# A change to a kernel

A Trainium2 kernel in raw Bass. Each change is traced through the code before it is run; then its result is given, and at the end why.

## The inputs

From the reference program:

~~~python
D_MODEL = 1024
BATCH = 1
SEQ = 256
DEPTH = 1
N_META = 16
CONV_WIDTH = 3
D_CONV = D_MODEL
CONV_GROUPS = 16
SB_HEAD_DIM = 64
SB_HEADS = 16
D_ATTN = SB_HEADS * SB_HEAD_DIM
N_BRANCH = 2
D_IN = 3 * D_CONV + 3 * D_ATTN + N_BRANCH * D_MODEL
D_FF = 2816
Q_BLOCK = 128
RMS_EPS = 1e-6
DEPTH_2 = 2
SSD_WIDTH = D_MODEL
SSD_HEAD_DIM = 64
SSD_HEADS = SSD_WIDTH // SSD_HEAD_DIM
SSD_GROUPS = 2
SSD_HEADS_PER_GROUP = SSD_HEADS // SSD_GROUPS
SSD_STATE = 64
SSD_CONV = 4
SSD_CHUNK = 128
SSD_CONV_DIM = SSD_WIDTH + 2 * SSD_GROUPS * SSD_STATE
GLA_HEADS = 8
GLA_VALUE_WIDTH = D_MODEL
GLA_KEY_WIDTH = D_MODEL // 2
GLA_HEAD_K = GLA_KEY_WIDTH // GLA_HEADS
GLA_HEAD_V = GLA_VALUE_WIDTH // GLA_HEADS
GLA_GATE_RANK = 16
GLA_GATE_NORMALIZER = 16.0
GLA_CHUNK = 64
EVEN_SPLITS = (SSD_WIDTH, SSD_CONV_DIM, SSD_HEADS, GLA_KEY_WIDTH, GLA_KEY_WIDTH, GLA_VALUE_WIDTH, GLA_GATE_RANK, GLA_VALUE_WIDTH)
EVEN_IN_WIDTH = sum(EVEN_SPLITS)
MOBA_HEADS = 16
MOBA_HEAD_DIM = 64
def setup_inputs(seed=0):
    out = dict(first_inputs(seed))
    for name, value in second_inputs(seed + 1).items():
        if name != "x":
            out[name + "_2"] = value
    return out
def setup_inputs(seed=0):
    import zlib
    import numpy as np
    out = dict(_drawn_inputs(seed))
    spreads = {}
    factors = {'b_gate': 7.532,
     'even_norm_2': 3.858,
     'even_conv_b_2': 6.131,
     'even_ssd_norm_2': 7.505,
     'even_gate_b_2': 5.795,
     'even_gla_norm_2': 8.0,
     'odd_norm_2': 8.0,
     'final_norm_2': 20.306,
     'even_d_skip_2': 22.345}
    for name, (base, spread) in spreads.items():
        noise = np.random.default_rng([zlib.crc32(name.encode()), seed]).standard_normal(out[name].shape)
        drawn = base * np.exp(spread * noise) if base else spread * noise
        out[name] = jnp.asarray(drawn.astype(out[name].dtype))
    for name, factor in factors.items():
        out[name] = (out[name] * factor).astype(out[name].dtype)
    return out
~~~

## The kernel

This version passes the check below. Parts that the changes do not touch are left out, as marked.

~~~python
from contextlib import ExitStack
import numpy as np
import concourse.bass as bass
from concourse import mybir
F32 = mybir.dt.float32
F32R = mybir.dt.float32r
I32 = mybir.dt.int32
ALU = mybir.AluOpType
ACT = mybir.ActivationFunctionType
AX_X = mybir.AxisListType.X
P = 128
D = 1024
KT = D // P
META = 16
L = 256
T = META + L
TA = META - 2
TC = TA - 2
NA = T - TA
# ... lines 20 to 23 left out
E_Z, E_XS, E_B, E_C, E_DT, E_Q, E_K, E_V, E_LR, E_G = 0, 1024, 2048, 2176, 2304, 2320, 2832, 3344, 4368, 4384
# ... lines 25 to 29 left out
def tiles_of_stream():
    out = []
    def w(stage, i, name, col, k=KT, k0=0):
        out.append((stage, i, [(name, kt, col) for kt in range(k0, k0 + k)], 1))
    def x(stage, i, name, col, n, wide):
        out.append((stage, i, [(name, kt, col + c * P) for kt in range(KT) for c in range(wide)], n))
    for i in range(KT):
        w("k", i, "w_in", 4096 + i * P)
    for i in range(2):
        x("v", i, "w_in", 5120 + i * 512, 3, 4)
    for i in range(KT):
        w("q", i, "w_in", 3072 + i * P)
        w("c", i, "w_in", 1024 + i * P)
        w("h", i, "w_in", 2048 + i * P)
        w("b", i, "w_in", i * P)
    for i in range(0, KT, 2):
        for j in (i, i + 1):
            w("gc", j, "w_in", 6144 + j * P)
            w("ga", j, "w_in", 7168 + j * P)
            w("pc", j, "w_proj_conv", j * P)
        for j in (i, i + 1):
            w("pa", j, "w_proj_attn", j * P)
    for i in range(KT):
        w("wo", i, "w_out", i * P)
    for i in range(FT):
        w("fu", i, "w_up_gate", i * P)
        w("fg", i, "w_up_gate", FF + i * P)
    for i in range(KT):
        w("fd", i, "w_down", i * P, FT)
# ... lines 59 to 73 stand in the diff
        w("eo1", i, "even_w_out_2", i * P)
    for i in range(KT):
        w("eo2", i, "even_w_out_2", i * P, k0=KT)
    for i in range(KT):
        w("mk", i, "odd_w_in_2", 1024 + i * P)
    for i in range(2):
        x("mv", i, "odd_w_in_2", 2048 + i * 512, 2, 4)
    for i in range(KT + MZ_LAG):
        if i < KT:
            w("mq", i, "odd_w_in_2", i * P)
        if i >= MZ_LAG:
            w("mz", i - MZ_LAG, "odd_w_in_2", 3072 + (i - MZ_LAG) * P)
    for i in range(KT):
        w("mo", i, "odd_w_out_2", i * P)
    return out
BPC = 8
CW = BPC * P
STREAM = tiles_of_stream()
FIRST_BLOCK, FIRST_OUT = {}, {}
_b = _o = 0
for _s, _i, _blocks, _n in STREAM:
    FIRST_BLOCK[_s, _i], FIRST_OUT[_s, _i] = _b, _o
    _b += len(_blocks)
# ... lines 97 to 100 left out
BLOCKS_OF = {(s, i): len(b) for s, i, b, n in STREAM}
OUTS_OF = {(s, i): n for s, i, b, n in STREAM}
# ... lines 103 to 114 left out
for _s, _i, _blocks, _n in STREAM:
# ... lines 116 to 120 left out
def build(nc, xT, params, weights, masks, gate_w2, out, scratch):
    with ExitStack() as ctx:
# ... lines 123 to 125 left out
        def S(name):
            if name not in sems:
                sems[name] = ctx.enter_context(nc.semaphore(name))
            return sems[name]
# ... lines 130 to 144 left out
        arena = sb("arena", ARENA)
# ... lines 146 to 150 left out
        xhi, xlo, H = v3(xhi_t[:], KT), v3(xlo_t[:], KT), v3(h_t[:], KT)
# ... lines 152 to 207 left out
        zs = A5(2, L)
        gs = A5(4, L)
# ... lines 210 to 228 left out
        eg = A10(2, L)
# ... lines 230 to 257 left out
            def sig(self, ins, name, k=1):
                ins.then_inc(S(name), k)
                self.n[name] = self.n.get(name, 0) + k
                self.last = (name, self.n[name])
                return ins
            def step(self, ins):
                return self.sig(ins, self.own)
            def settle(self):
                if self.last:
                    self.eng.wait_ge(S(self.last[0]), self.last[1])
# ... lines 268 to 272 left out
        for s_, i_, b_, n_ in STREAM:
            f = FIRST_BLOCK[s_, i_]
            for j in range(len(b_)):
                if (f + j) % BPC == BPC - 1:
                    if j == len(b_) - 1:
                        freed[(f + j) // BPC] = ("out_ready", FIRST_OUT[s_, i_] + n_)
                    elif n_ > 1:
                        parts += 1
                        freed[(f + j) // BPC] = ("chunk_read", parts)
                    else:
                        parts += 1
                        freed[(f + j) // BPC] = ("chunk_read", parts)
        def chunk_of(tile):
            f = FIRST_BLOCK[tile]
            return [c for c in range(f // BPC, (f + BLOCKS_OF[tile]) // BPC + 1)
                    if f <= c * BPC + BPC - 1 < f + BLOCKS_OF[tile]]
        taken = {}
        cnt = {}
        for s_, i_, b_, n_ in STREAM:
            name = {"gc": "gate_raw", "ga": "gate_raw", "pc": "conv_merged", "pa": "att_merged", "wo": "mout_ready",
                    "fd": "mout_ready", "fu": "u_ready", "fg": "ffn_y", "es": "small_ready", "ez": "z_half",
                    "eg": "z_half", "ev": "v_taken", "eb": "conv_in",
                    "ec": "conv_in", "ex": "conv_in", "eo1": "eo1_taken", "eo2": "h_ready", "mo": "h_ready", "mz": "mz_half"}.get(s_, "out_taken")
            for o in range(n_):
                if name == "h_ready" and s_ == "eo2" and i_ == 0:
# ... lines 298 to 304 stand in the diff
        @block.sync
        def _(sp_):
            half = KT // 2 * T
            for c in range(NCHUNKS):
                if c < 2:
                    sp_.dma_start(h_t[:, c * half:(c + 1) * half], xT[:, c * half:(c + 1) * half]).then_inc(
                        S(f"load_x{c}"), 16)
                if c >= RAW:
                    sp_.wait_ge(S("lo_ready"), c - RAW + 1)
                s = c % RAW
                sp_.dma_start(raw[:, s * CW:(s + 1) * CW], weights[c]).then_inc(S(f"raw{s}"), 16)
            for i in OUT_ORDER[0::2]:
                sp_.wait_ge(S("final"), OUT_ORDER.index(i) + 1)
                sp_.dma_start(out[:, i, :], mout[:, i, 0:L]).then_inc(S("stored"), 16)
            sp_.wait_ge(S("stored"), 16 * KT)
        @block.gpsimd
        def _(pool):
            g = Steps(pool, "pool_step")
            g.sig(nc.gpsimd.memset(keysT[:, :, T:3 * P], 0.0), "zeroed")
            g.sig(nc.gpsimd.memset(vals[:, 2, :], 0.0), "zeroed")
            def add_normed(first, t0):
                for kt in range(1, KT):
                    pool.wait_ge(S("normed"), first + kt + 1)
# ... lines 328 to 364 left out
            def gla_products(p):
# ... lines 366 to 373 left out
                for e in range(2):
                    rows = slice(64 * e, 64 * e + 64)
                    g.settle()
                    g.step(nc.gpsimd.tensor_tensor(qg[rows, k, e, :], eg[rows, k, :], e_q[rows, k, :], ALU.mult))
# ... lines 378 to 408 left out
        def _(act):
# ... lines 410 to 427 left out
            def feed(tile):
                for _ in chunk_of(tile):
                    split_hi()
# ... lines 431 to 440 left out
            def inverse_rms(dst, width, total, nth, src=None, cols=None):
                act.wait_ge(S("sums_ready"), nth)
                src = bank(SSB)[:, 0:width] if src is None else src
                a.step(A(dst, src, ACT.Ln, scale=1.0 / total, bias=epsb))
                a.settle()
                a.sig(A(dst, dst, ACT.Exp, scale=-0.5), "rms_ready")
# ... lines 447 to 495 left out
            for i in range(0, KT, 2):
                for j in (i, i + 1):
                    for k, s_ in enumerate(("gc", "ga")):
                        if (s_, j) != ("gc", 0):
                            feed((s_, j))
# ... lines 501 to 542 left out
            def tap(tile, ct, dst):
                n = CONVS.index(tile)
                act.wait_ge(S("conv_in"), n + 1)
                a.sig(A(dst, scr2[:, n % 2, 0:L], ACT.Identity, scale=pcol("even_conv", ct),
                        bias=pcol("even_conv_b", ct)), "conv_tap")
            def gate_logs(n):
# ... lines 549 to 551 left out
                for k in range(2):
                    b_ = bank(4)[:, L * k:L * k + L]
                    a.step(A(gtmp[:, k, :], b_, ACT.Abs, bias=pcol("gate_b", 2 * n + k), scale=-1.0))
                for k in range(2):
                    b_ = bank(4)[:, L * k:L * k + L]
                    a.step(A(grel[:, k, :], b_, ACT.Relu, bias=pcol("gate_b", 2 * n + k), scale=-1.0))
# ... lines 558 to 561 left out
            def half_tanh(tile, src):
                if tile in CONVS:
                    act.wait_ge(S("xconv"), CONVS.index(tile) + 1)
                else:
                    act.wait_ge(S("z_half"), taken[FIRST_OUT[tile]][1])
                a.sig(A(th[:, HALF[tile] % 2, :], src, ACT.Tanh), "z_tanh")
            def spread(u):
                act.dma_start(bc, scratch[2 * u:2 * u + 2, :].rearrange("(o h) t -> o h t", o=1)
                              .partition_broadcast(P)).then_inc(S("spread"), 16)
            feed(("es", 0))
            feed(("eb", 0))
            act.wait_ge(S("small_ready"), 1)
            a.step(A(small1[0:16, :], sm[0:16, :], ACT.Abs, bias=pcol("dt_bias")[0:16]))
            a.step(A(small2[0:16, :], sm[0:16, :], ACT.Relu, bias=pcol("dt_bias")[0:16]))
            a.step(A(acol[0:16, 0:1], pcol("a_log")[0:16], ACT.Exp))
            act.wait_ge(S("act_step"), a.n["act_step"] - 2)
            a.step(A(small1[0:16, :], small1[0:16, :], ACT.Exp, scale=-1.0))
            a.settle()
            a.sig(A(small1[0:16, :], small1[0:16, :], ACT.Ln, bias=one[0:16]), "dt_ln")
            feed(("ec", 0))
            tap(("eb", 0), 8, bT)
            gate_logs(0)
            act.wait_ge(S("acs_ready"), 1)
            act.dma_start(scratch, acs[0:16, :]).then_inc(S("bc_out"), 16)
# ... lines 586 to 605 stand in the diff
                need(act, "y_ready", u - 1)
                for h in (2 * u, 2 * u + 1):
                    for t in range(2):
                        w_ = slice(0, L) if t == 0 else slice(L, CC)
                        a.step(A(dec[:, h % 4, w_], bc[:, h % 2, P * t:L], ACT.Relu,
                                 bias=tkc[:, t, LR_ROW + h:LR_ROW + h + 1], scale=-1.0))
                done = a.n["act_step"]
                for n, h in enumerate((2 * u, 2 * u + 1)):
                    act.wait_ge(S("act_step"), done - 2 + 2 * n)
                    a.sig(A(dec[:, h % 4, :], dec[:, h % 4, :], ACT.Exp, scale=-1.0), "decay_exp")
                if u + 1 < KT:
                    spread(u + 1)
            def take_values(p):
                need(act, "gla_o", p - 1)
                for o in range(2):
                    n = FIRST_OUT["ev", p] + o
                    act.wait_ge(S("out_ready"), n + 1)
                    a.sig(A(vb[:, p % 2, o, :], bank(BANK_OF[n])[:, 0:L], ACT.Copy, scale=rcol[:, o:o + 1]), "v_taken")
            def take_keys(p):
                act.wait_ge(S("klT_ready"), p + 1)
                need(act, "kv_ready", p - 1)
                a.sig(A(klt[:, p % 2].rearrange("p a b -> p (a b)"), bank(6)[:, 0:L], ACT.Copy), "klt_ready")
            def ssd_high(u):
# ... lines 629 to 632 left out
            def gla_exps(p):
# ... lines 634 to 641 left out
                a.sig(A(eg[:, k, :], gcs[:, p, :], ACT.Exp, scale=-1.0 / 16), "gla_exp")
# ... lines 643 to 645 left out
            def gla_rms(p):
                exp_and_ln()
                act.wait_ge(S("gla_sums"), p + 1)
                need(act, "gla_og", 2 * p)
                a.settle()
                a.step(A(orv, bank(4), ACT.Ln, scale=1.0 / P, bias=epsb))
                a.settle()
                a.sig(A(orv, orv, ACT.Exp, scale=-0.5), "gla_rms")
            def gla_high(p):
                for h in (2 * p, 2 * p + 1):
                    act.wait_ge(S("gla_og"), h + 1)
                    a.sig(A(ehi[:, KT + h, :], gs[:, h % 4, :], ACT.Copy), "go_hi")
            feed(("ev", 0))
            decays(0)
            for p in range(4):
                u = 2 * p
                if p:
                    feed(("eq", p))
                    feed(("ek", p))
                    gla_squares(p - 1)
                gla_exps(p)
                if p:
                    feed(("ev", p))
# ... lines 669 to 679 stand in the diff
                ssd_high(u)
                if p < 3:
                    feed(("ex", u + 2))
                    tap(("ex", u + 2), u + 2, xs[:, u + 2, :])
                    half_tanh(("ex", u + 2), xs[:, u + 2, :])
                if p == 0:
                    gate_logs(1)
                feed(("ez", u + 1))
                half_tanh(("ez", u + 1), zs[:, 1, :])
                if p < 3:
                    decays(u + 2)
                feed(("eg", u + 1))
                half_tanh(("eg", u + 1), gs[:, (u + 1) % 4, :])
                ssd_high(u + 1)
                if p < 3:
                    feed(("ex", u + 3))
                    tap(("ex", u + 3), u + 3, xs[:, u + 3, :])
                    half_tanh(("ex", u + 3), xs[:, u + 3, :])
            gla_squares(3)
            exp_and_ln()
            feed(("eo1", 0))
            inverse_rms(rpost[:, 0:L], L, D, 6)
            gla_rms(3)
# ... lines 703 to 715 left out
            def soft_exp(j):
                for h in (2 * j, 2 * j + 1):
                    act.wait_ge(S("m_max"), h + 1)
                    q, s_ = h % 4, mst[:, h % 4, :]
                    a.step(A(pr[:, q, 0:P], pr[:, q, 0:P], ACT.Exp, scale=-1.0, bias=s_[:, 0:1],
                             accum_out=s_[:, 2:3]))
                    a.sig(A(pr[:, q, P:CC], pr[:, q, P:CC], ACT.Exp, scale=-1.0, bias=s_[:, 1:2],
                            accum_out=s_[:, 3:4]), "m_exp")
# ... lines 724 to 760 left out
        def _(dve):
            d = Steps(dve, "dve_step")
            V = nc.vector
            nxt = [0]
            TT, STT, TS = V.tensor_tensor, V.scalar_tensor_tensor, V.tensor_scalar
# ... lines 766 to 774 left out
            def feed(tile):
                for _ in chunk_of(tile):
                    split_lo()
            def result(tile, o=0, width=NA):
                n = FIRST_OUT[tile] + o
                dve.wait_ge(S("out_ready"), n + 1)
                return bank(BANK_OF[n])[:, 0:width]
            def x_low_of(kt, gain, t0, base):
                dve.wait_ge(S("x_hi"), base + kt + 1)
                d.sig(STT(out=xlo[:, kt, t0:T], in0=H[:, kt, t0:T], scalar=pcol(gain, kt),
# ... lines 785 to 795 left out
            for i in range(KT):
                r = result(("k", i), 0, T)
# ... lines 798 to 805 left out
            for i in range(2):
# ... lines 807 to 809 left out
                for o in range(3):
                    n = P if o < 2 else T - L
                    r = result(("v", i), o, 512)
# ... lines 813 to 815 left out
            def fail(h):
# ... lines 817 to 819 left out
                d.step(STT(out=fz[:, h % 2, :], in0=bank(4 + h % 2)[:, 0:ZC], scalar=0.0, in1=sp[:, h % 2, :],
# ... lines 821 to 823 left out
            def log_weight(h):
                dve.wait_ge(S("loga_ready"), h + 1)
                d.settle()
                d.sig(STT(out=fz[:, h % 2, :], in0=bank(4 + h % 2)[:, 0:ZC], scalar=0.0, in1=mask("stick_neg"),
# ... lines 828 to 836 left out
            for p in range(KT):
                r = result(("q", p), 0, NA)
                need(dve, "z_ready", p - 1)
                d.sig(STT(out=qpair[:, p % 2, TA:T], in0=r, scalar=0.125, in1=rinv[:, TA:T],
# ... lines 841 to 845 left out
                r = result(("c", p), 0, T - TC)
# ... lines 847 to 849 left out
                r = result(("h", p), 0, T - TC)
# ... lines 851 to 859 left out
                for j in (1, 2):
                    d.settle()
                    d.step(STT(out=c_, in0=ch[:, TC + j:T - 2 + j], scalar=pcol("conv_mix", KT * j + p), in1=c_,
# ... lines 863 to 866 left out
                r = result(("b", p), 0, NA)
# ... lines 868 to 876 left out
            def gate_raw(s, i, j):
                r = result((s, i), 0, NA)
# ... lines 879 to 881 left out
            def conv_branch(i):
                r = result(("pc", i), 0, NA)
# ... lines 884 to 890 left out
            for i in range(0, KT, 2):
# ... lines 892 to 898 left out
                for j in (i, i + 1):
                    r = result(("pa", j), 0, NA)
# ... lines 901 to 911 left out
            def out_tiles(stage, t0, base):
                for i in range(KT):
                    for _ in chunk_of((stage, i))[:-1]:
                        split_lo()
                    r = result((stage, i), 0, T - t0)
# ... lines 917 to 921 left out
            def post_norm(nth, gain_post, gain_pre, base, t0):
                dve.wait_ge(S("rms_ready"), nth)
                d.settle()
                def low(kt):
                    dve.wait_ge(S("x_hi"), base + kt + 1)
                    d.sig(STT(out=xlo[:, kt, t0:T], in0=H[:, kt, t0:T], scalar=pcol(gain_pre, kt),
                              in1=xhi[:, kt, t0:T].bitcast(F32), op0=ALU.mult, op1=ALU.subtract), "x_split")
                for kt in range(KT):
                    m = mout[:, kt, t0:T]
                    d.sig(STT(out=m, in0=m, scalar=pcol(gain_post, kt), in1=rpost[:, t0:T], op0=ALU.mult, op1=ALU.mult),
# ... lines 932 to 943 left out
            for i in range(FT):
                u, c_ = fu[:, i % 2, :], fcv[:, i % 2, :]
                r = result(("fu", i), 0, NA)
# ... lines 947 to 951 left out
                for j in (1, 2):
                    d.settle()
                    ins = STT(out=c_, in0=u[:, j:L + j], scalar=pcol("conv_ffn", FT * j + i), in1=c_,
                              op0=ALU.mult, op1=ALU.add)
                    d.sig(ins, "u_conv") if j == 2 else d.step(ins)
                r = result(("fg", i), 0, L)
# ... lines 958 to 968 left out
            dve.wait_ge(S("rms_ready"), 5)
            rL = rinv[:, META:T]
            r = result(("es", 0), 0, L)
            d.sig(TT(sm, r, rL, ALU.mult), "small_ready")
            feed(("es", 0))
            def conv_in(tile):
                r = result(tile, 0, L)
                d.settle()
                d.sig(TT(scr2[:, CONVS.index(tile) % 2, 3:3 + L], r, rL, ALU.mult), "conv_in")
            def conv_rest(tile, ct, dst):
                n = CONVS.index(tile)
                dve.wait_ge(S("conv_tap"), n + 1)
                for j in (1, 2, 3):
                    d.settle()
                    ins = STT(out=dst, in0=scr2[:, n % 2, j:L + j], scalar=pcol("even_conv", 10 * j + ct), in1=dst,
                              op0=ALU.mult, op1=ALU.add)
                    d.sig(ins, "xconv") if j == 3 else d.step(ins)
            def convolve(tile, ct, dst):
                conv_in(tile)
                feed(tile)
                conv_rest(tile, ct, dst)
            def z_full(tile, dst, src=None, name="dve_step", rows=slice(0, P)):
                src = dst if src is None else src
# ... lines 992 to 997 stand in the diff
                    d.sig(V.tensor_tensor_scan(gcs[:, 2 * n + k, :], mask("restart"), gtmp[:, k, :], 0.0, ALU.mult,
                                               ALU.add), "decay_sum")
            conv_in(("eb", 0))
            feed(("eb", 0))
            conv_in(("ec", 0))
            dve.wait_ge(S("dt_ln"), 1)
            d.step(TT(scans[0:16, :], small2[0:16, :], small1[0:16, :], ALU.add))
            d.step(TS(acol[0:16, 1:2], acol[0:16, 0:1], -1.0, None, ALU.mult))
            d.settle()
            d.step(TS(small2[0:16, :], scans[0:16, :], acol[0:16, 1:2], None, ALU.mult))
            d.settle()
            d.sig(V.tensor_tensor_scan(acs[0:16, :], mask("ones")[0:16, 0:L], small2[0:16, :], 0.0, ALU.mult, ALU.add),
                  "acs_ready")
            d.settle()
            d.sig(V.tensor_copy(scans[LR_ROW:LR_ROW + 16, :], acs[0:16, :]), "scans_ready")
            feed(("ec", 0))
# ... lines 1014 to 1027 stand in the diff
                need(dve, "gla_qk", p - 1)
                d.sig(STT(out=e_q[:, p % 2, :], in0=r, scalar=0.125, in1=rL, op0=ALU.mult, op1=ALU.mult), "out_taken")
            def take_keys(p):
                r = result(("ek", p), 0, L)
                d.sig(TT(e_k[:, p % 2, :], r, rL, ALU.mult), "out_taken")
            take_queries(0)
# ... lines 1034 to 1049 stand in the diff
                dtv = tkc[:, :, 2 * u:2 * u + 2].unsqueeze(3).to_broadcast([P, 2, 2, 64])
                d.sig(TT(xd.rearrange("p t (h c) -> p t h c", c=64),
                         bank(5)[:, 0:L].rearrange("p (t h c) -> p t h c", t=2, c=64), dtv, ALU.mult), "xd_ready")
            def ssd_y(u):
                dve.wait_ge(S("y_ready"), u + 1)
                d.sig(STT(out=xs[:, u, :], in0=xs[:, u, :], scalar=pcol("d_skip", u), in1=bank(5)[:, 0:L],
                          op0=ALU.mult, op1=ALU.add), "ssd_y")
            def gate_y(u):
                d.settle()
                d.sig(TT(xs[:, u, :], xs[:, u, :], zs[:, u % 2, :], ALU.mult), "yz_ready")
            def ssd_low(u):
                dve.wait_ge(S("ye_hi"), u + 1)
                d.sig(STT(out=elo[:, u, :], in0=xs[:, u, :], scalar=pcol("ssd_norm", u),
                          in1=ehi[:, u, :].bitcast(F32), op0=ALU.mult, op1=ALU.subtract), "ye_split")
            def gla_scores(p):
                dve.wait_ge(S("sc_ready"), p + 1)
                for t in range(2):
                    ins = V.copy_predicated(sc[:, t, :], mask("chunk").bitcast(I32), bank(6)[:, L * t:L * t + L])
                    d.sig(ins, "sc_taken") if t else d.step(ins)
            def gla_states(p):
                dve.wait_ge(S("kv_ready"), p + 1)
                kv = [bank((6, 4)[n % 2])[:, P * n:P * n + P] for n in range(3)]
                d.step(V.tensor_copy(st[:, 0, :], kv[0]))
                for n in (1, 2):
                    d.settle()
                    ins = STT(out=st[:, n, :], in0=st[:, n - 1, :], scalar=eg[:, p % 2, 64 * n + 63:64 * n + 64],
                              in1=kv[n], op0=ALU.mult, op1=ALU.add)
                    d.sig(ins, "st_ready") if n == 2 else d.step(ins)
            def gla_norm(p):
                dve.wait_ge(S("gla_rms"), p + 1)
                for hh in range(2):
                    w_ = slice(L * hh, L * hh + L)
                    ins = STT(out=orv[:, w_], in0=bank(6)[:, w_], scalar=pcol("gla_norm"), in1=orv[:, w_],
                              op0=ALU.mult, op1=ALU.mult)
                    d.sig(ins, "gla_on") if hh else d.step(ins)
                d.settle()
                for hh in range(2):
                    g_ = gs[:, (2 * p + hh) % 4, :]
                    d.sig(TT(g_, g_, orv[:, L * hh:L * hh + L], ALU.mult), "gla_og")
            def gla_low(p):
                for h in (2 * p, 2 * p + 1):
                    dve.wait_ge(S("go_hi"), h + 1)
                    d.sig(TT(elo[:, KT + h, :], gs[:, h % 4, :], ehi[:, KT + h, :].bitcast(F32), ALU.subtract),
                          "go_split")
            dve.wait_ge(S("tkc_ready"), 1)
            for p in range(4):
                u = 2 * p
                if p:
                    take_queries(p)
                    gla_states(p - 1)
                    feed(("eq", p))
                    z_full(("ex", u + 1), xs[:, u + 1, :], name="xsilu")
                    ssd_args(u)
                    take_keys(p)
                    feed(("ek", p))
                else:
                    ssd_args(0)
# ... lines 1107 to 1130 stand in the diff
                    conv_rest(("ex", u + 2), u + 2, xs[:, u + 2, :])
                z_half(("ez", u + 1), zs[:, 1, :])
                feed(("ez", u + 1))
                ssd_low(u)
                if p < 3:
                    z_full(("ex", u + 2), xs[:, u + 2, :], name="xsilu")
                z_half(("eg", u + 1), gs[:, (u + 1) % 4, :])
                ssd_y(u + 1)
                if p:
                    gla_scores(p)
                feed(("eg", u + 1))
                z_full(("ez", u + 1), zs[:, 1, :])
                gate_y(u + 1)
                z_full(("eg", u + 1), gs[:, (u + 1) % 4, :])
                ssd_low(u + 1)
                if p == 0:
                    decay_sums(1)
                    gla_scores(0)
                if p < 3:
                    convolve(("ex", u + 3), u + 3, xs[:, u + 3, :])
            gla_states(3)
            def residual(stage, then):
                for i in range(KT):
                    r = result((stage, i), 0, L)
# ... lines 1155 to 1162 left out
            for i in range(KT):
                r = result(("eo1", i), 0, L)
                t_ = zs[:, i % 2, :]
# ... lines 1166 to 1177 left out
            for i in range(KT):
                r = result(("mk", i), 0, L)
                d.sig(TT(mkT[:, i, :], r, rL, ALU.mult), "out_taken")
# ... lines 1181 to 1185 left out
            for i in range(2):
# ... lines 1187 to 1189 left out
                for o in range(2):
                    r = result(("mv", i), o, 512)
                    d.sig(TS(mval[:, o, 512 * i:512 * i + 512], r, rcol[:, o:o + 1], None, ALU.mult), "out_taken")
                split_lo()
            def scores_max(j):
                dve.wait_ge(S("s_ready"), j + 1)
                for h in (2 * j, 2 * j + 1):
                    s_, t_ = pr[:, h % 4, :], mst[:, h % 4, :]
                    b_ = bank(4 + 2 * (j % 2) + h % 2)
                    for t in range(2):
                        w_ = slice(0, P) if t == 0 else slice(P, CC)
                        ins = V.tensor_tensor_reduce(out=s_[:, w_], in0=b_[:, w_], in1=mask("causal_neg")[:, w_],
# ... lines 1202 to 1204 left out
            def normalise(j):
# ... lines 1206 to 1210 left out
                for h in (2 * j, 2 * j + 1):
                    s_, t_ = pr[:, h % 4, :], mst[:, h % 4, :]
                    for t in range(2):
                        w_ = slice(0, P) if t == 0 else slice(P, CC)
                        ins = TS(s_[:, w_], s_[:, w_], t_[:, 6 + t:7 + t], None, ALU.mult)
# ... lines 1216 to 1223 left out
            for i in range(KT + 1):
                if i >= 1:
                    scores_max(i - 1)
                if i < KT:
                    r = result(("mq", i), 0, L)
                    need(dve, "s_ready", i - 1)
                    d.sig(STT(out=mqp[:, i % 2, :], in0=r, scalar=0.125, in1=rL, op0=ALU.mult, op1=ALU.mult),
# ... lines 1231 to 1236 left out
                if i >= MZ_LAG:
                    j = i - MZ_LAG
                    r = result(("mz", j), 0, L)
                    d.settle()
                    d.sig(STT(out=mz[:, j % 2, :], in0=r, scalar=0.5, in1=rL, op0=ALU.mult, op1=ALU.mult), "mz_half")
# ... lines 1242 to 1244 left out
                if i >= MZ_LAG:
                    dve.wait_ge(S("mz_tanh"), j + 1)
                    d.step(STT(out=mzs[:, j % 4, :], in0=mzs[:, j % 4, :], scalar=1.0, in1=mz[:, j % 2, :],
# ... lines 1248 to 1254 left out
            d.sig(STT(out=mout[:, KT - 1, 0:L], in0=H[:, KT - 1, META:T], scalar=pcol("final_norm", KT - 1), in1=rL,
                      op0=ALU.mult, op1=ALU.mult), "final")
            for i in range(KT - 1):
                d.sig(TT(mout[:, i, 0:L], mout[:, i, 0:L], rL, ALU.mult), "final")
        @block.tensor
        def _(pe):
# ... lines 1261 to 1267 left out
            def project(tile, hi, lo, a, b, ready=None, toks=None):
                f, nb, no = FIRST_BLOCK[tile], BLOCKS_OF[tile], FIRST_OUT[tile]
                for o in range(OUTS_OF[tile]):
                    bank_free(no + o)
                step = 1 if toks is None else nb // KT
                for j in range(0, nb, step):
                    c, kt = (f + j) // BPC, j // step
                    at = (c % RING) * CW + ((f + j) % BPC) * P
                    if (f + j) % BPC == 0 or j == 0:
                        pe.wait_ge(S("lo_ready"), c + 1)
                    if ready is not None:
                        ready(kt)
                    first, last = j == 0, j + step >= nb
                    outs = [None] if toks is None else toks
                    for o, tok in enumerate(outs):
                        for n, (w_, x_) in enumerate(((whi, hi), (whi, lo), (wlo, hi))):
                            wt = w_[:, at:at + step * P]
                            s0, s1 = first and n == 0, last and n == 2
                            if tok is None:
                                ins = mm(bank(BANK_OF[no])[:, 0:b - a], wt, x_[:, kt, a:b], start=s0, stop=s1)
                            else:
                                t0, t1 = tok
                                ins = mm(bank(BANK_OF[no + o])[0:t1 - t0, 0:step * P], x_[:, kt, t0:t1], wt,
                                         start=s0, stop=s1)
                        if last:
                            ins.then_inc(S("out_ready"), 1)
                    if (f + j + step) % BPC == 0 and not last:
                        ins.then_inc(S("chunk_read"), 1)
            def project_together(tiles, hi, lo, spans, ready, after=None):
                for tile in tiles:
                    bank_free(FIRST_OUT[tile])
                for kt in range(KT):
                    ready(kt)
                    for tile, (a, b) in zip(tiles, spans):
# ... lines 1302 to 1307 left out
                        for n, (w_, x_) in enumerate(((whi, hi), (whi, lo), (wlo, hi))):
# ... lines 1309 to 1321 left out
            def rinv_by_token(starts, nth):
                pe.wait_ge(S("rms_ready"), nth)
                for n, (t0, t1) in enumerate(starts):
# ... lines 1325 to 1327 left out
            toksL = [(META, META + P), (META + P, T)]
# ... lines 1329 to 1334 left out
            for i in range(2):
                project(("v", i), xhi, xlo, 0, T, toks=toks3)
            def scores(p):
                pe.wait_ge(S("out_taken"), Q_TAKEN[p])
                need(pe, "loga_taken", 2 * p)
                for n, (c0, k0, t0) in enumerate(SEG):
# ... lines 1341 to 1357 left out
            def attend(p):
                pe.wait_ge(S("a_ready"), 2 * p + 2)
                need(pe, "att_split", p - 1)
                for n, (c0, k0, t0) in enumerate(SEG):
# ... lines 1362 to 1406 left out
                    S("sums_ready"), 1)
            for i in range(KT):
                project(("wo", i), yhi[:, MERGED], ylo[:, MERGED], 0, NA,
                        (lambda kt: pe.wait_ge(S("merged_split"), kt + 1)) if i == 0 else None)
            out_sums(1, KT, TA)
            project_together([("fu", 0), ("fg", 0), ("fu", 1)], xhi, xlo, [(TA, T), (META, T), (TA, T)], x_ready(KT))
            sums(2 * KT, TA, T, 3)
            project(("fg", 1), xhi, xlo, META, T)
            for i in range(2, FT):
                project(("fu", i), xhi, xlo, TA, T)
                project(("fg", i), xhi, xlo, META, T)
            for i in range(KT):
                project(("fd", i), fhi, flo, 0, L,
                        (lambda kt: pe.wait_ge(S("ffn_split"), kt + 1)) if i == 0 else None)
            out_sums(2, 3 * KT, META)
            project_together([("es", 0), ("eb", 0), ("ec", 0)], xhi, xlo, [(META, T)] * 3, x_ready(2 * KT))
            sums(4 * KT, META, T, 5)
            def low_ranks(n):
                for k in range(2):
                    i = 2 * n + k
                    ins = mm(bank(4)[:, L * k:L * k + L], gw2[:, P * i:P * i + P], sm, start=True, stop=True)
                ins.then_inc(S("lowrank"), 1)
            project(("ex", 0), xhi, xlo, META, T)
# ... lines 1430 to 1435 stand in the diff
            pe.wait_ge(S("scans_ready"), 1)
            for t in range(2):
# ... lines 1438 to 1444 stand in the diff
                for t in range(2):
# ... lines 1446 to 1451 stand in the diff
                for t in range(2):
                    ins = tr(bank(5)[:, P * t:P * t + P], xs[:, u, P * t:P * t + P], ident)
                ins.then_inc(S("xT_ready"), 1)
            def ssd_heads(u):
                pe.wait_ge(S("xd_ready"), u + 1)
                for h in (2 * u, 2 * u + 1):
                    pe.wait_ge(S("m_ready"), h + 1)
                    rows = slice(64 * (h % 2), 64 * (h % 2) + 64)
                    for t in range(2):
                        ins = mm(bank(5)[rows, P * t:L], xd[:, t, rows], dec[:, h % 4, (0, L)[t]:(L, CC)[t]],
                                 start=t == 0, stop=t == 1, skip_group_check=True)
                ins.then_inc(S("y_ready"), 1)
            def ssd_sums():
                pe.wait_ge(S("sum_part"), KT - 1)
                mm(bank(SSB)[:, 0:L], ones, sqacc, start=True, stop=True).then_inc(S("sums_ready"), 1)
            def turn_keys(p):
                pe.wait_ge(S("gla_kl"), p + 1)
                need(pe, "gla_on", p)
                for t in range(2):
                    ins = tr(bank(6)[:, P * t:P * t + P], kb[:, p % 2, P * t:P * t + P], ident)
                ins.then_inc(S("klT_ready"), 1)
            def gla_scores(p):
                pe.wait_ge(S("gla_qk"), p + 1)
# ... lines 1475 to 1492 left out
            def gla_out(p):
                pe.wait_ge(S("st_ready"), p + 1)
                ob = bank(6).rearrange("p (e t) -> p e t", e=2)
                for t in range(2):
                    for e in range(2):
                        mm(ob[:, e, P * t:P * t + P], vb[:, p % 2, t, P * e:P * e + P], sc[:, t, P * e:P * e + P],
                           start=t == 0 and e == 0, stop=False, skip_group_check=True)
                for n in (1, 2, 3):
                    ins = mm(ob[:, :, 64 * n:64 * n + 64], st[:, n - 1, :], qg[:, p % 2, :, 64 * n:64 * n + 64],
                             start=False, stop=n == 3, skip_group_check=True)
                ins.then_inc(S("gla_o"), 1)
            def gla_sums(p):
                pe.wait_ge(S("gla_sq"), p + 1)
                mm(bank(4), ones, osq, start=True, stop=True).then_inc(S("gla_sums"), 1)
            pe.wait_ge(S("tkc_ready"), 1)
            for p in range(4):
                u = 2 * p
                if p:
                    project(("eq", p), xhi, xlo, META, T)
                    turn_x(u)
                    gla_kv(p - 1)
                    project(("ek", p), xhi, xlo, META, T)
                    gla_out(p - 1)
# ... lines 1516 to 1536 stand in the diff
                gla_scores(p)
                if p < 3:
                    project(("ex", u + 3), xhi, xlo, META, T)
            gla_kv(3)
            def ssd_out(i):
                project(("eo1", i), ehi, elo, 0, L,
                        (lambda kt: pe.wait_ge(S("ye_split"), kt + 1)) if i == 0 else None)
            ssd_out(0)
            ssd_sums()
            gla_out(3)
            ssd_out(1)
            gla_sums(3)
            for i in range(2, KT):
                ssd_out(i)
            for i in range(KT):
                project(("eo2", i), ehi[:, KT:], elo[:, KT:], 0, L,
                        (lambda kt: pe.wait_ge(S("go_split"), kt + 1)) if i == 0 else None)
            project(("mk", 0), xhi, xlo, META, T, x_ready(3 * KT))
            out_sums(3, 5 * KT, META)
            for i in range(1, KT):
                project(("mk", i), xhi, xlo, META, T)
            rinv_by_token(toksL, 7).then_inc(S("rinv_T"), 1)
            for i in range(2):
                project(("mv", i), xhi, xlo, META, T, toks=toksL)
# ... lines 1561 to 1578 left out
            def m_attend(j):
                pe.wait_ge(S("p_taken"), 2 * j + 2)
                b_ = bank(4 + 2 * (j % 2))
                for t, (c0, c1) in enumerate(((0, L), (L, CC))):
                    for e in range(2):
                        h, rows = 2 * j + e, slice(64 * e, 64 * e + 64)
                        ins = mm(b_[rows, P * t:L], mval[:, t, 64 * h:64 * h + 64], prT[:, e, c0:c1],
# ... lines 1586 to 1640 left out
def kernel(**inputs):
# ... lines 1642 to 1644 left out
    mats = {k: f[k][0] for k in ("w_in", "w_proj_conv", "w_proj_attn", "w_out", "w_up_gate", "w_down", "even_w_in_2",
                                 "even_w_out_2", "odd_w_in_2", "odd_w_out_2")}
    small = np.zeros((D, P), np.float32)
    small[:, 0:16] = mats["even_w_in_2"][:, E_DT:E_DT + 16]
    small[:, LR_ROW:LR_ROW + 16] = mats["even_w_in_2"][:, E_LR:E_LR + 16]
# ... lines 1650 to 1652 left out
    for _, _, blocks, _ in STREAM:
# ... lines 1654 to 1683 left out
~~~

## The check

Each version is built for the chip and then run in the instruction-level simulator with its race detector on. The run must end, and the outputs must be finite and agree with the reference within bounds. A version can fail by a data race, a semaphore race, a deadlock, NaN or inf, wrong values, a read of memory that it has not written, or a refusal by the build. The simulator fills memory that was never written with NaN and refuses most reads of bytes that still belong to an earlier tile.

## Change 1, to the kernel above

~~~diff
--- before.py
+++ after.py
@@ -59,15 +59,18 @@
     w("es", 0, "small", 0)
     w("eb", 0, "even_w_in_2", E_B)
     w("ec", 0, "even_w_in_2", E_C)
-    for i in (0, 1):
-        w("ex", i, "even_w_in_2", E_XS + i * P)
+    w("ex", 0, "even_w_in_2", E_XS)
+    w("ez", 0, "even_w_in_2", E_Z)
+    w("eg", 0, "even_w_in_2", E_G)
+    w("ex", 1, "even_w_in_2", E_XS + P)
     for p in range(4):
         w("eq", p, "even_w_in_2", E_Q + p * P)
         w("ek", p, "even_w_in_2", E_K + p * P)
         x("ev", p, "even_w_in_2", E_V + p * 256, 2, 2)
         for u in (2 * p, 2 * p + 1):
-            w("ez", u, "even_w_in_2", E_Z + u * P)
-            w("eg", u, "even_w_in_2", E_G + u * P)
+            if u:
+                w("ez", u, "even_w_in_2", E_Z + u * P)
+                w("eg", u, "even_w_in_2", E_G + u * P)
             if u + 2 < KT:
                 w("ex", u + 2, "even_w_in_2", E_XS + (u + 2) * P)
     for i in range(KT):
@@ -298,7 +301,9 @@
                     cnt[name] = 2 * KT
                 cnt[name] = cnt.get(name, 0) + 1
                 taken[FIRST_OUT[s_, i_] + o] = (name, cnt[name])
-        HALF = {t: n for n, t in enumerate((s_, i_) for s_, i_, b_, n_ in STREAM if s_ in ("eb", "ec", "ex", "ez", "eg"))}
+        FIRST_HALVES = [("eb", 0), ("ec", 0), ("ez", 0), ("ex", 0), ("eg", 0), ("ex", 1)]
+        HALVES = [(s_, i_) for s_, i_, b_, n_ in STREAM if s_ in ("eb", "ec", "ex", "ez", "eg")]
+        HALF = {t: n for n, t in enumerate(FIRST_HALVES + [t for t in HALVES if t not in FIRST_HALVES])}
         CONVS = [t for t in HALF if t[0] in ("eb", "ec", "ex")]
         K_TAKEN = [taken[FIRST_OUT["ek", p]][1] for p in range(4)]
         OUT_ORDER = [KT - 1] + list(range(KT - 1))
@@ -586,20 +591,26 @@
             feed(("ex", 0))
             tap(("ec", 0), 9, cvo)
             half_tanh(("eb", 0), bT)
-            feed(("ex", 1))
+            feed(("ez", 0))
             tap(("ex", 0), 0, xs[:, 0, :])
             half_tanh(("ec", 0), cvo)
+            feed(("eg", 0))
             act.wait_ge(S("bc_out"), 16)
             spread(0)
-            feed(("eq", 0))
+            act.wait_ge(S("xsilu"), 1)
+            half_tanh(("ez", 0), zs[:, 0, :])
+            feed(("ex", 1))
             tap(("ex", 1), 1, xs[:, 1, :])
             half_tanh(("ex", 0), xs[:, 0, :])
+            feed(("eq", 0))
+            half_tanh(("eg", 0), gs[:, 0, :])
             feed(("ek", 0))
             act.wait_ge(S("rinv_T"), 2)
             a.step(A(rcol[:, 0:1], bank(6)[:, 0:1], ACT.Copy))
             a.step(A(rcol[:, 1:2], bank(6)[:, P:P + 1], ACT.Copy))
             a.sig(A(tkc, bank(6)[:, 256:512].rearrange("p (a b) -> p a b", a=2), ACT.Copy), "tkc_ready")
             a.settle()
+            act.wait_ge(S("xsilu"), 3)
             half_tanh(("ex", 1), xs[:, 1, :])
             def decays(u):
                 act.wait_ge(S("spread"), 16 * (u + 1))
@@ -669,11 +680,13 @@
                 take_values(p)
                 if p:
                     gla_rms(p - 1)
-                feed(("ez", u))
-                half_tanh(("ez", u), zs[:, 0, :])
+                if p:
+                    feed(("ez", u))
+                    half_tanh(("ez", u), zs[:, 0, :])
                 decays(u + 1)
-                feed(("eg", u))
-                half_tanh(("eg", u), gs[:, u % 4, :])
+                if p:
+                    feed(("eg", u))
+                    half_tanh(("eg", u), gs[:, u % 4, :])
                 if p:
                     gla_high(p - 1)
                 take_keys(p)
@@ -992,6 +1005,10 @@
                 n = HALF[tile]
                 dve.wait_ge(S("z_tanh"), n + 1)
                 d.sig(STT(out=dst, in0=th[rows, n % 2, :], scalar=1.0, in1=src, op0=ALU.add, op1=ALU.mult), name)
+            def z_half(tile, dst):
+                r = result(tile, 0, L)
+                d.settle()
+                d.sig(STT(out=dst, in0=r, scalar=0.5, in1=rL, op0=ALU.mult, op1=ALU.mult), "z_half")
             def decay_sums(n):
                 dve.wait_ge(S("gate_sp"), n + 1)
                 for k in range(2):
@@ -1014,14 +1031,19 @@
             conv_rest(("eb", 0), 8, bT)
             conv_in(("ex", 0))
             feed(("ex", 0))
+            z_half(("ez", 0), zs[:, 0, :])
+            feed(("ez", 0))
             conv_rest(("ec", 0), 9, cvo)
             z_full(("eb", 0), bT, name="xsilu")
+            z_half(("eg", 0), gs[:, 0, :])
+            feed(("eg", 0))
             conv_in(("ex", 1))
             feed(("ex", 1))
             decay_sums(0)
             for g_ in range(2):
                 r = slice(64 * g_, 64 * g_ + 64)
                 z_full(("ec", 0), cT[r, g_, :], cvo[r], "xsilu" if g_ else "dve_step", r)
+            z_full(("ez", 0), zs[:, 0, :])
             conv_rest(("ex", 0), 0, xs[:, 0, :])
             def take_queries(p):
                 r = result(("eq", p), 0, L)
@@ -1034,16 +1056,13 @@
             feed(("eq", 0))
             conv_rest(("ex", 1), 1, xs[:, 1, :])
             z_full(("ex", 0), xs[:, 0, :], name="xsilu")
+            z_full(("eg", 0), gs[:, 0, :])
             take_keys(0)
             feed(("ek", 0))
             z_full(("ex", 1), xs[:, 1, :], name="xsilu")
             for g_ in range(2):
                 dve.wait_ge(S("cb_ready"), g_ + 1)
                 d.sig(TT(cb[:, g_, :], bank(4 + g_)[:, 0:CC], mask("causal"), ALU.mult), "cb_taken")
-            def z_half(tile, dst):
-                r = result(tile, 0, L)
-                d.settle()
-                d.sig(STT(out=dst, in0=r, scalar=0.5, in1=rL, op0=ALU.mult, op1=ALU.mult), "z_half")
             def ssd_args(u):
                 dve.wait_ge(S("xT_ready"), u + 1)
                 d.settle()
@@ -1107,24 +1126,21 @@
                 feed(("ev", p))
                 if p:
                     ssd_y(u)
-                z_half(("ez", u), zs[:, 0, :])
-                if p:
+                    z_half(("ez", u), zs[:, 0, :])
                     gla_norm(p - 1)
-                feed(("ez", u))
-                if p:
+                    feed(("ez", u))
                     ssd_args(u + 1)
-                z_half(("eg", u), gs[:, u % 4, :])
-                feed(("eg", u))
-                if p == 0:
-                    ssd_y(0)
-                z_full(("ez", u), zs[:, 0, :])
-                gate_y(u)
-                z_full(("eg", u), gs[:, u % 4, :])
-                if p:
+                    z_half(("eg", u), gs[:, u % 4, :])
+                    feed(("eg", u))
+                    z_full(("ez", u), zs[:, 0, :])
+                    gate_y(u)
+                    z_full(("eg", u), gs[:, u % 4, :])
                     gla_low(p - 1)
                 if p < 3:
                     conv_in(("ex", u + 2))
                 if p == 0:
+                    ssd_y(0)
+                    gate_y(0)
                     ssd_args(1)
                 if p < 3:
                     feed(("ex", u + 2))
@@ -1430,6 +1446,8 @@
             pe.wait_ge(S("load_gate"), 16)
             pe.wait_ge(S("small_ready"), 1)
             low_ranks(0)
+            project(("ez", 0), xhi, xlo, META, T)
+            project(("eg", 0), xhi, xlo, META, T)
             project(("ex", 1), xhi, xlo, META, T)
             project(("eq", 0), xhi, xlo, META, T)
             rinv_by_token(toksL, 5)
@@ -1438,7 +1456,6 @@
                 ins = tr(bank(6)[:, 256 + P * t:256 + P * t + P], scans[:, P * t:P * t + P], ident)
             ins.then_inc(S("rinv_T"), 1)
             project(("ek", 0), xhi, xlo, META, T)
-            project(("ev", 0), xhi, xlo, META, T, toks=toksL)
             pe.wait_ge(S("xsilu"), 2)
             pe.wait_ge(S("gate_ln"), 1)
             for g_ in range(2):
@@ -1446,6 +1463,7 @@
                     ins = mm(bank(4 + g_)[:, (0, L)[t]:(L, CC)[t]], bT[:, P * t:P * t + P], cT[:, g_, P * t:L],
                              start=t == 0, stop=t == 1, skip_group_check=True)
                 ins.then_inc(S("cb_ready"), 1)
+            project(("ev", 0), xhi, xlo, META, T, toks=toksL)
             def turn_x(u):
                 pe.wait_ge(S("xsilu"), 2 + u + 1)
                 need(pe, "ssd_y", u)
@@ -1516,21 +1534,19 @@
                     project(("ev", p), xhi, xlo, META, T, toks=toksL)
                     ssd_heads(u)
                     gla_sums(p - 1)
-                project(("ez", u), xhi, xlo, META, T)
-                if p:
+                    project(("ez", u), xhi, xlo, META, T)
                     turn_x(u + 1)
+                    project(("eg", u), xhi, xlo, META, T)
                 else:
                     pe.wait_ge(S("cb_taken"), 2)
                     turn_x(0)
-                project(("eg", u), xhi, xlo, META, T)
-                if p == 0:
+                    project(("ex", 2), xhi, xlo, META, T)
                     ssd_heads(0)
                     low_ranks(1)
+                    turn_x(1)
                 turn_keys(p)
-                if p < 3:
+                if 0 < p < 3:
                     project(("ex", u + 2), xhi, xlo, META, T)
-                if p == 0:
-                    turn_x(1)
                 project(("ez", u + 1), xhi, xlo, META, T)
                 ssd_heads(u + 1)
                 project(("eg", u + 1), xhi, xlo, META, T)
~~~

### Trace

1. Hunks in order.
- STREAM: the start becomes es, eb, ec, ex0, ez0, eg0, ex1, eq0, ek0, ev0, ex2, ez1, eg1, ex3. Chunk numbers, output numbers and bank assignment follow from it.
- HALF: starts eb0=0, ec0=1, ez0=2, ex0=3, eg0=4, ex1=5. It indexes `th` and the `z_tanh` counts.
- ACT prelude: feeds and tanhs of ez0 and eg0 move up, with new waits `xsilu`>=1 and >=3. The ACT loop drops both for p=0.
- DVE: `z_half` is defined earlier. ez0 and eg0 are halved and completed in the prelude, and the p=0 body is reordered.
- PE: ez0 and eg0 are projected before ex1, and the cb products go before ev0. In p=0, ex2 precedes `ssd_heads(0)` and `turn_x(1)` precedes `turn_keys`.

2. Do feeds and projections follow the stream? ACT feeds es, eb, ec, ex0, ez0, eg0, ex1, eq0, ek0, ev0, then ex2, ez1, eg1, ex3. DVE feeds in the same order. PE projects ex0, ez0, eg0, ex1, eq0, ek0, ev0, ex2, then ez1, eg1, ex3 (`if 0 < p < 3` prevents a second ex2). The number of feeds equals the number of chunks: the p=0 feeds removed from the loop reappear in the prelude. For p>=1 the order is ez, eg, ex(u+2), as in STREAM.

3. Do the counts in `taken` still match? `z_half` gives ez0=1, eg0=2, ez1=3; DVE emits them in that order. `conv_in` gives eb 1, ec 2, ex0 3, ex1 4, ex2 5, which DVE also follows. `out_taken` for eq0 then ek0 keeps its order. CONVS filters HALF to eb, ec, ex0, ex1, ex2, so the `scr2` slots are 0,1,0,1,0. The write of ex0 follows `conv_rest(eb)`, and that of ex1 follows `conv_rest(ec)`. Each `conv_rest` waits for `conv_tap`, so ACT's read of the slot is finished too.

4. Does the ACT order of tanhs match HALF? It runs eb(0), ec(1), ez0(2), ex0(3), eg0(4), ex1(5), then in the loop ex2(6), ez1(7), eg1(8), ex3(9). HALF's remainder in stream order is exactly that, so `z_tanh >= n+1` means the right tile.

5. Can a tanh overwrite `th[n%2]` before `z_full` of n-2 has read it?
- n=2 overwrites eb's slot: `act.wait_ge(S("xsilu"), 1)`, and xsilu 1 is z_full(eb).
- n=3 overwrites ec's slot: its `xconv` wait is 3, raised by `conv_rest(ex0)`, which DVE runs after both halves of z_full(ec). VectorE is strict FIFO, and the settles in conv_rest wait for the preceding operation.
- n=4 overwrites ez0's slot: its own wait, z_half>=2, is too early, since z_half(eg0) precedes z_full(ez0). Is there a hole? ACT has already waited for xconv 3, and DVE issues `z_full(("ez", 0), zs[:, 0, :])` before conv_rest(ex0), whose first settle waits for that very dve_step. The earlier ACT wait supplies the order.
- n=5 overwrites ex0's slot: xsilu counts eb 1, ec 2, ex0 3, and the new wait is for 3.
- n=6 has xconv 5, from conv_rest(ex2), long after z_full(eg0). n=7 has z_half 3, after z_full(ex1). n=8 has z_half 4, issued after z_full(ex2).

6. Deadlock in the prelude? DVE z_half(ez0) needs PE ez0, which needs small_ready (already given) and earlier feeds. conv_rest(ec) needs conv_tap 2: ACT passes gate_logs(0) once low_ranks(0) is done, which PE issues before ez0. z_full(eb) needs tanh 1, which needs xconv 1. z_half(eg0) needs PE eg0. ACT tanh(ez0) needs bc_out, xsilu 1 and z_half 1, all available. DVE conv_in(ex1) needs PE ex1; feed(ex1) needs ACT's feed, which comes after tanh(ez0). z_full(ez0) needs z_tanh 3. conv_rest(ex0) needs tap 3, issued earlier. ACT then taps ex1 (conv_in 4) and takes tanh(ex0) on xconv 3. z_full(ex0) and z_full(eg0) need z_tanh 4 and 5, and neither ACT step waits for a later DVE step.

7. The tail of the prelude: ACT waits rinv_T 2; PE gives it after eq0, whose project needs only feeds and taken outputs that DVE produces before take_queries(0). ACT then waits xsilu 3, from z_full(ex0); DVE before it needs only z_tanh 4. z_full(ex1) gets z_tanh 6. PE's cb products wait xsilu 2 and gate_ln 1, both given without ev0. DVE takes cb from banks 4 and 5, then enters the loop. ev0 after cb needs earlier chunks only, and feed(ek0) precedes DVE's cb wait.

8. Loop p=0: PE waits cb_taken 2, does turn_x(0), projects ex2, then `ssd_heads(0)`. DVE runs ssd_args(0), feed(ev0), conv_in(ex2), ssd_y(0), gate_y(0), ssd_args(1). conv_in(ex2) needs PE ex2, which precedes ssd_heads(0), so DVE's conv wait does not hold up PE. turn_x(1) needs ssd_y>=1 and xsilu 4: ssd_y(0) stands before ssd_args(1), which waits xT_ready 2. ACT: take_keys(0) needs turn_keys(0), now after turn_x(1); DVE reaches ssd_y(0) without ACT's feed(ex2), because its own feed(ex2) comes later. ACT decays(0) and decays(1) precede take_keys, so the m products are not starved by ACT. Pool's wait order between m_ready and gla_kl stands in left-out lines.

9. PSUM sharing: bank 5 is written by turn_x(0), read for xd, written by ssd_heads(0) after xd_ready, read by ssd_y(0), and rewritten by turn_x(1) after `need(pe, "ssd_y", u)`. Bank 4: low_ranks(1) follows cb_taken 2, and gate_logs(0) reads were covered by gate_ln before cb. Bank 6: turn_keys follows PE's tkc_ready wait. The PSUM rule of guarding by bank is met on these edges.

10. Values and memory: gate_y(0) settles behind ssd_y(0), and zs[:,0] was completed earlier on the same engine. z_half(ez2) at p=1 comes after gate_y(0) on DVE, and ssd_high reads xs. gs[:,0] is next halved at p=2 (eg4), as formerly. `rL` and `result` exist before `z_half`. Where zs and gs lie in the arena is in left-out lines, so an earlier tenant cannot be checked; the printed lines show none.

11. Weighing: no count, order or lifetime broke. The riskiest new access is tanh(eg0) writing th slot 0 over ez0; it is closed by the earlier xconv 3 wait behind z_full(ez0). The remaining risk is the arena placement of zs/gs and the hidden Pool order. The forecast is a pass.

Verdict before the run: it passes the check (chance of passing: 82 in 100).

### Result

The version passed the check. It also gave the right result on a Trainium2 chip.

## Why change 1 passed

A near version failed with a data race:

~~~text
RaceCondition: Single-core race (core 0)
WRITE(arena) without proper synchronization with prior op READ(arena) which is DVE instruction #529, but this WRITE is only synchronized with DVE instructions through #528.
Prior Instruction I-4254 : DVE TensorScalarPtr wait:S[z_tanh]>=1 out=[dt.float32@arena_set+13832:[[17600, 128], [1, 256]]] in=[dt.float32@arena_set+5888:[[17600, 128], [1, 256]], 1, dt.float32@arena_set+13832:[[17600, 128], [1, 256]]] op0=AluOpType.add reverse0=False op1=AluOpType.mult reverse1=False apply_transpose=False is_tensor_scalar_addr=False is_scalar_tensor_tensor=True is_tensor_tensor_scan=False negate_second_output=False  update:S[xsilu]++1
[cut]
~~~

From that version to this one:

~~~diff
--- before.py
+++ after.py
@@ -598,4 +598,5 @@
             act.wait_ge(S("bc_out"), 16)
             spread(0)
+            act.wait_ge(S("xsilu"), 1)
             half_tanh(("ez", 0), zs[:, 0, :])
             feed(("ex", 1))
@@ -610,4 +611,5 @@
             a.sig(A(tkc, bank(6)[:, 256:512].rearrange("p (a b) -> p a b", a=2), ACT.Copy), "tkc_ready")
             a.settle()
+            act.wait_ge(S("xsilu"), 3)
             half_tanh(("ex", 1), xs[:, 1, :])
             def decays(u):
~~~

The change raises the number of tanhs that pass through the two `th` slots in the prelude from four to six. `half_tanh(("ez", 0), ...)` has number 2, so it writes slot 0, which `z_full(("eb", 0), ...)` must already have read. Its own wait, `z_half` at 1, comes too early: DVE issues `z_half(("ez", 0), ...)` before that read. ACT's strongest other knowledge is `xconv` 2, from the preceding tanh of ec. `act.wait_ge(S("xsilu"), 1)` supplies the order.

The near version lacks that line. The message's prior instruction waits `S[z_tanh]>=1` and increments `xsilu`, which fits `z_full` of eb. Its write is ordered only through DVE #528, likely the last tap of `conv_rest(("ec", 0), ...)`, issued just before #529. The message does not name the writer; likely it is the tanh of ez0.

The second added wait closes the same hole in slot 1. Tanh 5 (ex1) overwrites ex0's value, and `xconv` 4 comes from `conv_rest(("ex", 1), ...)`, before `z_full(("ex", 0), ...)`. `xsilu` 3 closes it; a version lacking only this wait was not run.

Tanh 4 (eg0) needs no added wait: ACT already has `xconv` 3, given after `z_full(("ez", 0), ...)`.

The rule comes from the code's two-slot indexing and the message: a write must be ordered after the slot's last read.

The trace in hindsight. Step 5 decided it: it walked each overwrite of a `th` slot in the prelude and found both added waits, plus the `xconv` 3 argument for eg0. One false step: step 7, "DVE before it needs only z_tanh 4". Before `z_full(("ex", 0), ...)` DVE also waits `conv_tap` 4 in `conv_rest(("ex", 1), ...)`, `out_ready` for eq0 and `hi_ready` in `feed(("eq", 0))`; all three come without the later ACT wait, so no cycle arises.

Steps 7 to 10 leaned on left-out lines for chunk lead, Pool's order and arena placement. The pass settles those doubts for this version in the simulator, and the chip run gave the right result.

To carry over. When more producers are moved into a two-slot scratch buffer, check for every overwrite that the writer's waits cover the consumer's read of two entries earlier; a wait on the new tile's own input can fire before that read.
